# A change to a kernel

A Trainium2 kernel in Tile. Each change is traced through the code before it is run; then its result is given, and at the end why.

## The inputs

From the reference program:

~~~python
D_MODEL = 1024
BATCH = 1
SEQ = 256
DEPTH = 1
HEAD_DIM = 64
FOX_HEADS = 6
DIL_CONFIGS = ((128, 1), (512, 4), (2048, 16))
DIL_HEADS_PER_GROUP = 2
DIL_GROUPS = len(DIL_CONFIGS)
DIL_HEADS = DIL_HEADS_PER_GROUP * DIL_GROUPS
MEM_HEADS = 4
MEM_LEN = 256
FOX_W = FOX_HEADS * HEAD_DIM
DIL_W = DIL_HEADS * HEAD_DIM
MEM_W = MEM_HEADS * HEAD_DIM
N_BRANCHES = 3
QBLK = 128
DBLK = 128
T5_BUCKETS = 32
T5_MAX_EXACT = T5_BUCKETS // 2
T5_MAX_DISTANCE = 2048
N_EXPERTS = 32
TOP_K = 4
D_FF_EXPERT = D_MODEL
SWIGLU_LIMIT = 7.0
SWIGLU_ALPHA = 1.702
EBLK = 128
LN_EPS = 1e-5
DEEPNORM_ALPHA = (2 * DEPTH) ** 0.25
DEEPNORM_BETA = (8 * DEPTH) ** -0.25
OFF_FOX_QKV = 0
OFF_FOX_F = OFF_FOX_QKV + 3 * FOX_W
OFF_DIL_QKV = OFF_FOX_F + FOX_HEADS
OFF_MEM_Q = OFF_DIL_QKV + 3 * DIL_W
OFF_GATES = OFF_MEM_Q + MEM_W
D_IN = OFF_GATES + N_BRANCHES * D_MODEL
kernel_name = 'hybrid_fox_dilated_mem_moe_block'
~~~

The reference program's inputs, by name, type and shape:

~~~text
x: float32 [1, 256, 1024]
mem: float32 [1, 256, 1024]
w_in: float32 [1, 1024, 5638]
b_fgate: float32 [1, 6]
t5_bias: float32 [32, 6]
w_mem_kv: float32 [1, 1024, 512]
w_br_fox: float32 [1, 384, 1024]
w_br_dil: float32 [1, 384, 1024]
w_br_mem: float32 [1, 256, 1024]
w_out: float32 [1, 1024, 1024]
ln1_g: float32 [1, 1024]
ln1_b: float32 [1, 1024]
w_router: float32 [1, 1024, 32]
b_router: float32 [1, 32]
w_exp_in: float32 [1, 32, 1024, 2048]
b_exp_in: float32 [1, 32, 2048]
w_exp_out: float32 [1, 32, 1024, 1024]
b_exp_out: float32 [1, 32, 1024]
ln2_g: float32 [1, 1024]
ln2_b: float32 [1, 1024]
~~~

## The kernel

This version passes the check below. Parts that the changes do not touch are left out, as marked.

~~~python
import math
from contextlib import ExitStack
import numpy as np
import concourse.bass as bass
import concourse.tile as tile
from concourse import mybir
from concourse.bass import ds
from concourse._compat import with_exitstack
F32 = mybir.dt.float32
F32R = mybir.dt.float32r
BF16 = mybir.dt.bfloat16
I32 = mybir.dt.int32
AF = mybir.ActivationFunctionType
ALU = mybir.AluOpType
AX = mybir.AxisListType
PSUM = bass.MemoryType.PSUM
DRAM = bass.MemoryType.DRAM
P = 128
T = 256
D = 1024
KD = D // P
HD = 64
NE = 32
TOPK = 4
C = 64
FF = 1024
NEG = -1e30
ALPHA = 2.0 ** 0.25
EPS = 1e-5
LIMIT = 7.0
SWA = 1.702
SHIFT = 1000.0
DILS = (1, 4, 16)
GB = 2
LASTK = 2
CI, CIO, CSEL, CSUM, CUS, CI2 = 0, 128, 256, 288, 320, 448
CNU, CM, COH, CEND = 448, 704, 960, 1344
# ... lines 38 to 59 left out
def group_rows():
    g = np.zeros((3, 6), np.float32)
    for h in range(6):
        g[h // 2, h] = 1.0
    return g
@with_exitstack
def block_kernel(ctx: ExitStack, tc: tile.TileContext, x, xT, memT, w_in, b_fgate, t5, w_mem_kv, w_br, w_out,
                 ln, ln1c, w_router, b_router, w1, b1, w2, b2, cst, grp, out):
    nc = tc.nc
    kp = lambda ap: ap.rearrange("(k p) f -> p k f", p=P)
    more_, extra_ = [], []
    const = ctx.enter_context(tc.tile_pool(name="const", bufs=1))
    slots = ctx.enter_context(tc.tile_pool(name="slots", bufs=1))
    dram = ctx.enter_context(tc.tile_pool(name="dram", bufs=1, space=DRAM))
    def slot(i, k, f):
        pool = {"m": more_, "e": extra_}.get(i[0], slots)
        pool = pool[0] if isinstance(pool, list) else pool
        t = pool.tile([P, {"m0": 4096}.get(i, 1024 if i[0] == "w" else 2048)], F32, tag=i, name="slot_" + i)
        return t[:, 0:k * f].rearrange("p (k f) -> p k f", k=k)
    c2 = const.tile([P, CI2], F32, name="c2")
    ident, IOTA, SEL = c2[:, CI:CIO], c2[:, CIO:CSEL], c2[:, CSEL:CSUM]
    lnc = const.tile([P, 2, KD], F32, name="lnc")
    place = lambda i, dt, name: const.tile([P, D], dt, tag=f"zn{i}", name=name)
    gate = const.tile([P, 2, NE], F32, name="gate")
    posx = const.tile([P, 2, NE], F32, name="posx")
    gov = const.tile([P, 2, NE], F32, name="gov")
    over = const.tile([P, 1], I32, name="over")
    sel_bf = const.tile([P, NE], BF16, name="sel_bf")
    b1s = const.tile([P, 2 * FF], BF16, name="b1s")
    b2s = const.tile([P, D], BF16, name="b2s")
    lnr = const.tile([C, 512], F32R, name="lnr")
    s = const.tile([P, 2, GB, C], F32R, name="s")
    def places(b):
        for tt in range(2):
            i = nc.vector.tensor_tensor(
                s[:, tt], IOTA[:, None, 0:C].to_broadcast([P, GB, C]),
                posx[:, tt, b * GB:(b + 1) * GB, None].to_broadcast([P, GB, C]), op=ALU.is_equal)
        return i.ins
    pacc_s = ctx.enter_context(ExitStack())
    with ExitStack() as s1:
        s5 = s1.enter_context(ExitStack())
        pp = s5.enter_context(tc.tile_pool(name="pp", bufs=3, space=PSUM))
        s2 = s1.enter_context(ExitStack())
        pa = s2.enter_context(tc.tile_pool(name="pa", bufs=1, space=PSUM))
        at = s2.enter_context(tc.tile_pool(name="at", bufs=2))
        cs = at.tile([P, CEND - CI2], F32, name="cs", bufs=1)
        CONST = lambda a, b: cs[:, a - CI2:b - CI2]
        NU, MASK = CONST(CNU, CM), CONST(CM, COH)
        tab = at.tile([35, 6], F32, name="tab", bufs=1)
        bf_b = at.tile([P, 6], F32, name="bf_b", bufs=1)
        n_raw, n_w = [0], [0]
        FIRST = (("s", 3, 384), ("p", 4, 512)) * 3 + (("pT", 2, 512), ("p", 4, 512), ("pT", 2, 512))
        def split(src, hi, lo):
            k, f = src.shape[1:]
            if n_raw[0] < len(FIRST):
                tag, n, m = FIRST[n_raw[0]]
                w = at.tile([P, 2, m], F32, tag=tag, name="raw", bufs=n).rearrange("p a b -> p (a b)")[:, 0:k * f]
                w = w.rearrange("p (k f) -> p k f", k=k)
            else:
                w = slot(f"w{n_raw[0] % 4}", k, f)
            n_raw[0] += 1
            nc.sync.dma_start(w, src)
            nc.scalar.copy(hi, w)
            nc.vector.tensor_sub(lo, w, hi.bitcast(F32))
        def halves(i):
            v = [slot(i + j, KD, T).rearrange("p (s k) f -> p s k f", s=2) for j in "01"]
            return lambda u, k: v[k // 4][:, u, k % 4].bitcast(F32R), v
        def load_x(v, src, k0, k1):
            k = slice(k0 % 4, k0 % 4 + k1 - k0)
            split(src[:, k0:k1], *(v[k0 // 4][:, u, k].bitcast(F32R) for u in range(2)))
        def weights(src, ring, step=2, before=None):
            pieces = []
            k, f = src.shape[1:]
# ... lines 133 to 148 left out
        EARLY, LATE = (4, 5, 6, 7, 0, 1, 2, 3), (4, 5, 6, 7)
        def product(ps, a, b, ca, cb, ks, first=True, last=True):
            for j, k in enumerate(ks):
                for i, (u, v) in enumerate(((0, 0), (0, 1), (1, 0))):
                    nc.tensor.matmul(ps, a(u, k)[:, ca], b(v, k)[:, cb], start=first and i + j == 0,
                                     stop=last and i == 2 and j == len(ks) - 1)
        def cols(i, n=P):
            return slice(i * n, (i + 1) * n)
        def tokens(xt, w, c0, n, tt, name, ps=None):
            ps = ps or pp.tile([P, 512], F32, tag="pp", name=name)
            product(ps[:, :n], xt, w, cols(tt), slice(c0, c0 + n), range(KD))
            return ps
        def qk(xt, w, c0, n, scale, name, rev=False):
            t = at.tile([P, 3, T], F32, tag="qk", name=name, bufs=4)
            for b in range(n):
                ps = pp.tile([P, 512], F32, tag="pp", name=name)
                product(ps[:, :T], w, xt, slice(c0 + b * P, c0 + (b + 1) * P), slice(0, T), range(KD))
                if rev:
                    nc.vector.tensor_scalar_mul(t[:, b, ::-1], ps[:, :T], 0.125)
                elif scale:
                    nc.scalar.mul(t[:, b, :], ps[:, :T], 0.125)
                else:
                    nc.vector.tensor_copy(t[:, b, :], ps[:, :T])
            return t
# ... lines 173 to 178 left out
        v_m = at.tile([P, 2, 384], F32, tag="v", name="v_m", bufs=3)
        for tt in range(2):
            ps = tokens(mT, wkv, 256, 256, tt, "ps_v", pa.tile([P, 512], F32, tag="po", name="po_v") if tt else None)
# ... lines 182 to 190 left out
        CAUSAL, TURNED, ALL = ((0, 0), (1, 0), (1, 1)), ((0, 0), (0, 1), (1, 0)), ((0, 0), (0, 1), (1, 0), (1, 1))
        def rows(blocks):
            n = [sum(q == i for q, _ in blocks) * P for i in range(2)]
            return (0, n[0]), (n[0], n[0] + n[1])
        def scores(qt_, kt_, pr, blocks, name):
            sc = pa.tile([P, 2, 512], F32, tag="sc", name=name)
            for j in range(2):
                r = slice(j * HD, (j + 1) * HD)
                for q, (a, b) in enumerate(rows(blocks)):
                    nc.tensor.matmul(sc[:, j, a:b], qt_[r, pr, q * P:(q + 1) * P], kt_[r, pr, 0:b - a], start=True, stop=True)
            return sc
        def exps(sc, blocks, bias, name, s=None):
            st = at.tile([P, 3, 4], F32, tag="st", name="st_" + name, bufs=5)
            p = at.tile([P, 2, 512], F32, tag="p", name="p_" + name, bufs=4)
# ... lines 205 to 209 left out
            else:
                if s is None:
                    s = at.tile([P, 2, 384], F32, tag="s", name="s_" + name, bufs=3)
# ... lines 213 to 224 left out
        def weighted(p, blocks, sc4, v, vc, pr, name):
# ... lines 226 to 229 left out
            pT = at.tile([P, 2, 512], F32, tag="pT", name="pT_" + name, bufs=2)
            for j in range(2):
                for q, (a, b) in enumerate(rows(blocks)):
                    nc.vector.tensor_scalar_mul(p[:, j, a:b], p[:, j, a:b], sc4[:, 2 * j + q:2 * j + q + 1])
                pt = pa.tile([P, 512], F32, tag="pt", name="pt_" + name, bufs=2)
# ... lines 235 to 240 left out
            po = pa.tile([P, 512], F32, tag="po", name="po_" + name)
# ... lines 242 to 246 left out
            if blocks is TURNED:
                o = at.tile([P, T], F32, tag="o", name="o_" + name)
# ... lines 249 to 254 left out
        for pr in range(2):
            p, st = exps(scores(q_m, k_m, pr, ALL, "sc_m"), ALL, None, "m")
            rd = at.tile([P, 4], F32, tag="rd", name="rd", bufs=1)
# ... lines 258 to 261 left out
        v_f = at.tile([P, 2, 384], F32, tag="v", name="v_f", bufs=3)
        z = at.tile([P, 4, 2, 6], F32, tag="z", name="z", bufs=1)
        for tt in range(2):
# ... lines 265 to 271 left out
        logf = at.tile([P, 2, 4, NE], F32, tag="logf", name="logf", bufs=1)
        nc.gpsimd.memset(logf, 0.0)
        for tt in range(2):
# ... lines 275 to 279 left out
        pt = pa.tile([P, 512], F32, tag="po", name="po_t")
        nc.tensor.matmul(pt[0:6, :384], tab, CONST(COH, CEND)[0:35], start=True, stop=True)
        tw = at.tile([P, 2, 384], F32, tag="s", name="tw", bufs=3)[0:6, 0]
        nc.vector.tensor_copy(tw, pt[0:6, :384])
        td = dram.tile([6, 384], F32, name="td")
        nc.gpsimd.dma_start(td, tw)
        toep = at.tile([P, 6, T], F32, name="toep", bufs=1)
        toep_load = nc.gpsimd.dma_start(toep, bass.AP(tensor=td.tensor, offset=td.offset, ap=[[1, P], [384, 6], [1, T]]))
        po = pa.tile([P, 512], F32, tag="po", name="po_c")
# ... lines 289 to 291 left out
        ckf = at.tile([P, T], F32, tag="o", name="ckf")
        nc.vector.tensor_copy(ckf, po[:, 0:T])
        ckp = at.tile([P, T], BF16, name="ckp", bufs=1)
        pt = pa.tile([P, 512], F32, tag="pt", name="pt_c", bufs=2)
        for q in range(2):
            nc.tensor.transpose(pt[:, 32 * q:32 * (q + 1)], ckf[0:32, q * P:(q + 1) * P], ident[0:32, 0:32])
        cq = at.tile([P, 64], F32, tag="cq", name="cq", bufs=1)
        nc.vector.tensor_copy(cq, pt[:, 0:64])
        parts(nc.vector, ckf, ckp)
        for pr in range(3):
            dec = at.tile([P, 2, 384], F32, tag="s", name="dec", bufs=3)
            ck = pa.tile([P, 2, T], F32, tag="pt", name="pt_d", bufs=2)
# ... lines 304 to 312 left out
            rd = at.tile([P, 4], F32, tag="rd", name="rd", bufs=1)
            nc.vector.reciprocal(rd, st[:, 2])
            weighted(p, CAUSAL, rd, v_f, pr * P, pr, "f")
        def early_gate(b):
            wg = weights(w_in[f"g{2 * b}"], LATE)
            for m in range(4):
                ps = pp.tile([P, 512], F32, tag="pp", name="ps_g")
                product(ps[:, :T], wg, xTs, cols(m), slice(0, T), range(KD))
                nc.scalar.activation(gate01[:, 4 * b + m], ps[:, :T], AF.Sigmoid)
# ... lines 322 to 324 left out
        v_d = at.tile([P, 2, 384], F32, tag="v", name="v_d", bufs=3)
        dil = []
        lse = at.tile([P, 6, 12], F32, tag="lse", name="lse", bufs=1)
# ... lines 328 to 341 left out
        mg = at.tile([P, 3, 4], F32, tag="mg", name="mg", bufs=1)
# ... lines 343 to 358 left out
        TILES = {"reuse_waits": "tile"}
        s5.close()
        more_.append(ctx.enter_context(tc.tile_pool(name="more", bufs=1, **TILES)))
        p3 = s1.enter_context(tc.tile_pool(name="p3", bufs=2, side="right", **TILES))
        s3 = s1.enter_context(ExitStack())
        s4 = s1.enter_context(ExitStack())
        pg = s4.enter_context(tc.tile_pool(name="pg", bufs=1, **TILES))
        pz = s3.enter_context(tc.tile_pool(name="pz", bufs=8, space=PSUM, **TILES))
        def bank(name):
            return pz.tile([P, 512], F32, tag="z", name=name)
        zT = [place(2 + tt, F32, "zT").rearrange("p (k f) -> p k f", k=KD) for tt in range(2)]
        wsum = p3.tile([P, 2, 4, NE], F32, name="wsum", bufs=1)
        xs = p3.tile([P, 2, D], F32, name="xs", bufs=1)
        nc.gpsimd.dma_start(xs, x.rearrange("(t p) d -> p t d", p=P))
        br_b = p3.tile([P, NE], F32, name="br_b", bufs=1)
        nc.gpsimd.dma_start(br_b, b_router.partition_broadcast(P))
        wrb = p3.tile([P, 2, KD, NE], F32, name="wrb", bufs=1)
        nc.gpsimd.dma_start(wrb[:, 0], kp(w_router))
        us_bf = p3.tile([P, 2, P], BF16, name="us_bf", bufs=1)
# ... lines 378 to 381 left out
        ones = p3.tile([P, P], F32, name="ones", bufs=1)
# ... lines 383 to 386 left out
        rows_ = p3.tile([P, 2, NE], F32, name="rows_", bufs=1)
# ... lines 388 to 404 left out
        for c in range(2):
            gates = [gate01[:, 4 * b:4 * b + 4] for b in range(2)] if c == 0 else []
            for b in range(len(gates), 3):
# ... lines 408 to 412 left out
                g = pg.tile([P, 4, T], F32, tag=f"gt{b}", name=f"gt{b}", bufs=1) if b else slot("h3", 4, T)
# ... lines 414 to 416 left out
            mg_t.append(pg.tile([P, 2, 4, T], F32, tag=f"mg{c}", name=f"mg{c}", bufs=1))
# ... lines 418 to 432 left out
        py = s3.enter_context(tc.tile_pool(name="py", bufs=1, space=PSUM, side="right", **TILES))
        y = [[py.tile([P, 512], F32, tag=f"y{tt}{c}", name=f"y{tt}{c}") for c in range(2)] for tt in range(2)]
        pz = s3.enter_context(tc.tile_pool(name="pr", bufs=2, space=PSUM, **TILES))
        def bank2(name):
            return pz.tile([P, 512], F32, tag="q", name=name)
        ps = bank2("ps_w")
# ... lines 439 to 442 left out
        for k in range(KD - LASTK):
            for tt in range(2):
                for c in range(2):
                    product(y[tt][c], mgT, wo, cols(tt), cols(c, 512), (k,), k == 0, False)
        zero = p3.tile([P, NE], F32, name="zero", bufs=1)
        nc.gpsimd.memset(zero, 0.0)
        st = p3.tile([P, 2, 2, 6], F32, name="st", bufs=1)
        def turn_back(tt, k0, n):
            ps = bank("ps_z")
            for i in range(n):
                nc.tensor.transpose(ps[:, cols(i)], xs[:, tt, cols(k0 + i)], ident)
            nc.scalar.copy(zT[tt][:, k0:k0 + n], ps[:, 0:n * P].rearrange("p (a b) -> p a b", a=n))
        DVE, ACT, POOL = mybir.EngineType.DVE, mybir.EngineType.Activation, mybir.EngineType.Pool
        mask = p3.tile([P, 2, NE], BF16, name="mask", bufs=1)
        mv = [p3.tile([P, 4], F32, tag="mv", name="mv") for tt in range(2)]
        lu = [p3.tile([P, NE], F32, tag="lu", name="lu") for tt in range(2)]
        lg = [p3.tile([P, NE], F32, tag="lg", name="lg") for tt in range(2)]
        m8 = [p3.tile([P, 8], F32, tag="m8", name="m8") for tt in range(2)]
        gt = [p3.tile([P, 3, NE], F32, tag="gt", name="gt") for tt in range(2)]
        sm = [p3.tile([P, 1], F32, tag="sm", name="sm") for tt in range(2)]
        rp = [p3.tile([P, P], F32, tag="rp", name="rp") for tt in range(2)]
        most = p3.tile([P, 1], F32, name="most", bufs=1)
        pr, pl = [None, None], [None, None]
        def last_product(tt, c0, n):
            c = c0 // 512
            product(y[tt][c][:, c0 % 512:c0 % 512 + n], mgT, wo, cols(tt), slice(c0, c0 + n), range(KD - LASTK, KD), False, True)
        def residual_in(tt, c0, n):
            zt = xs[:, tt, c0:c0 + n]
            nc.vector.scalar_tensor_tensor(zt, zt, ALPHA, y[tt][c0 // 512][:, c0 % 512:c0 % 512 + n], op0=ALU.mult, op1=ALU.add)
        def half_stats(tt, c):
            nc.vector.bn_stats(st[:, tt, c], xs[:, tt, cols(c, 512)])
        def variance(tt):
            nc.vector.bn_aggr(mv[tt][:, 0:2], st[:, tt].rearrange("p a b -> p (a b)"))
            nc.vector.tensor_scalar_add(mv[tt][:, 2:3], mv[tt][:, 1:2], EPS)
            nc.scalar.sqrt(mv[tt][:, 2:3], mv[tt][:, 2:3])
        def scale(tt):
            m = mv[tt]
            nc.vector.reciprocal(m[:, 3:4], m[:, 2:3])
            nc.vector.tensor_scalar(m[:, 2:3], m[:, 0:1], m[:, 3:4], -1.0, op0=ALU.mult, op1=ALU.mult)
            nc.vector.scalar_tensor_tensor(lu[tt], rows_[:, 0], m[:, 2:3], rows_[:, 1], op0=ALU.mult, op1=ALU.add)
        def route(tt, ks):
            if ks[0] == 0:
                pr[tt] = bank2("ps_r")
            for k in ks:
                nc.tensor.matmul(pr[tt][32 * (k % 4):32 * (k % 4) + 32, 0:P], wrb[:, 0, k, :], zT[tt][:, k], start=k < 4, stop=k >= 4)
        def logits(tt):
            nc.scalar.copy(rp[tt], pr[tt][:, 0:P])
            pl[tt] = bank2("ps_l")
            nc.tensor.matmul(pl[tt][:, 0:NE], rp[tt], c2[:, CSUM:CUS], start=True, stop=True)
        def choice(tt):
            nc.vector.scalar_tensor_tensor(lg[tt], pl[tt][:, 0:NE], mv[tt][:, 3:4], lu[tt], op0=ALU.mult, op1=ALU.add)
            nc.vector.max(m8[tt], lg[tt])
            g, fourth = gt[tt], m8[tt][:, 3:4]
            nc.vector.tensor_scalar(g[:, 0], lg[tt], fourth, None, op0=ALU.is_gt, op1=ALU.add, accum_out=sm[tt])
            nc.vector.tensor_scalar(g[:, 1], lg[tt], fourth, None, op0=ALU.is_equal)
            nc.vector.tensor_tensor_scan(g[:, 2], g[:, 1], zero, sm[tt], op0=ALU.add, op1=ALU.add)
            nc.vector.scalar_tensor_tensor(g[:, 2], g[:, 2], float(TOPK), g[:, 1], op0=ALU.is_le, op1=ALU.mult)
            nc.vector.tensor_add(mask[:, tt, :], g[:, 0], g[:, 2])
        zn_hi, zn_lo = ([place(2 * i + tt, F32R, n) for tt in range(2)] for i, n in enumerate(("zn_hi", "zn_lo")))
        def normal(tt, cc, eng):
            zn, m = xs[:, tt, cc], mv[tt]
            a = nc.scalar.activation(zn_hi[tt][:, cc], zn, AF.Identity, scale=m[:, 3:4], bias=m[:, 2:3])
            nc.vector.tensor_scalar(zn, zn, m[:, 0:1], m[:, 3:4], op0=ALU.subtract, op1=ALU.mult)
            return a.ins, eng.tensor_sub(zn_lo[tt][:, cc], zn, zn_hi[tt][:, cc].bitcast(F32)).ins
        with tc.manual_schedule(engines={DVE, ACT, POOL}):
# ... lines 508 to 541 left out
            nc.tensor.matmul(ps[:, 2 * NE:3 * NE], us_bf[:, 1, :], mask[:, 0, :], start=True, stop=False)
            nc.tensor.matmul(ps[:, 2 * NE:3 * NE], us_bf[:, 1, :], mask[:, 1, :], start=False, stop=True)
            first = normal(1, cols(0, 256), nc.gpsimd)
            pos = ps[:, 0:2 * NE].rearrange("p (a b) -> p a b", a=2)
            nc.vector.scalar_tensor_tensor(posx, mask, -SHIFT, pos, op0=ALU.mult, op1=ALU.add)
            first += (places(0),)
        with ExitStack() as after:
            for i in first:
                after.enter_context(tc.issue_after(i))
            nc.vector.tensor_reduce(most, ps[:, 2 * NE:3 * NE], axis=AX.X, op=ALU.max)
            nc.vector.tensor_copy(over, most)
# ... lines 553 to 556 left out
            for tt in range(2):
                ex = p3.tile([P, NE], F32, tag="ex", name="ex")
                sx = p3.tile([P, 4], F32, tag="smx", name="smx")
                nc.vector.tensor_scalar_mul(sx[:, 0:1], m8[tt][:, 0:1], -1.0)
                nc.scalar.activation(ex, lg[tt], AF.Exp, bias=sx[:, 0:1])
                nc.vector.scalar_tensor_tensor(ex, ex, 1.0, mask[:, tt, :], op0=ALU.mult, op1=ALU.mult, accum_out=sx[:, 1:2])
                nc.vector.reciprocal(sx[:, 2:3], sx[:, 1:2])
                nc.vector.tensor_scalar_mul(gate[:, tt, :], ex, sx[:, 2:3])
            nc.vector.scalar_tensor_tensor(gov, posx, C - SHIFT, gate, op0=ALU.is_ge, op1=ALU.mult)
        s4.close()
        extra_.append(ctx.enter_context(tc.tile_pool(name="extra", bufs=1, **TILES)))
        s3.close()
        pacc = pacc_s.enter_context(tc.tile_pool(name="pacc", bufs=1, space=PSUM, side="right", **TILES))
        acc = [[pacc.tile([P, 512], F32, tag=f"acc{tt}{c}", name=f"acc{tt}{c}") for c in range(2)] for tt in range(2)]
    with ExitStack() as s1:
        p2 = s1.enter_context(tc.tile_pool(name="p2", bufs=2, side="right", **TILES))
        pw = s1.enter_context(tc.tile_pool(name="pw", bufs=1, space=PSUM, **TILES))
        xe = {}
        def gather(b):
            if b:
                places(b)
            t = p2.tile([P, KD, GB * C], F32, tag="xe", name="xe")
            for k in range(0, KD, 2):
                ps = pw.tile([P, 512], F32, tag="t", name="ps_x")
                mm = None
                for i in range(2):
                    with ExitStack() as after:
                        if mm is not None:
                            after.enter_context(tc.issue_after(mm.ins))
                        for n in range(4):
                            tt, zz = n // 2, (zn_hi, zn_lo)[n % 2]
                            mm = nc.tensor.matmul(ps[:, i * GB * C:(i + 1) * GB * C], zz[tt][:, (k + i) * P:(k + i + 1) * P],
                                                  s[:, tt].rearrange("p a b -> p (a b)"), start=n == 0, stop=n == 3)
                for i in range(2):
                    g, b_ = (lnc[:, j, k + i:k + i + 1] for j in range(2))
                    if b == 0 and k == 0:
                        nc.scalar.activation(t[:, k + i, :], ps[:, i * GB * C:(i + 1) * GB * C], AF.Identity, scale=g, bias=b_)
                    else:
                        nc.vector.tensor_scalar(t[:, k + i, :], ps[:, i * GB * C:(i + 1) * GB * C], g, b_, op0=ALU.mult,
                                                op1=ALU.add)
            xe[b] = t
        seq = [(w1, 0, u) for u in range(8)]
        for e in range(NE):
            seq += [(w1, e + 1, u) for u in range(8)] if e + 1 < NE else []
            seq += [(w2, e, u) for u in range(4)]
        turn = (("h0",), ("h1",), ("h2",), ("m0",), ("m1",), ("x0",), ("x1",), ("o0",), ("o1",), ("h3",), ("e2",), ("e0",), ("w0", "w1"), ("w2", "w3"), ("h4",), ("h5",),
                ("h6",), ("h7",), ("e1",))
        ready, n_s, n_u = [], 0, 0
        def part_of(w, e, u, h):
            if w is w1:
                return kp(w1[e])[:, u, h * FF:(h + 1) * FF]
            if e < NE - 1:
                return kp(w2[e])[:, 2 * u + h]
            k = 4 * (u % 2) + 2 * h
            return kp(w2[e])[:, k:k + 2, u // 2 * 512:(u // 2 + 1) * 512]
        def unit():
            nonlocal n_s, n_u
            if not ready:
                i = turn[n_s % len(turn)]
                n_s += 1
                w, e, u = seq[n_u]
                n = 2 if i == ("m0",) and n_u + 1 < len(seq) else 1
                if len(i) == 2:
                    halves = [slot(j, 1, 1024)[:, 0] for j in i]
                else:
                    t = slot(i[0], 2 * n, 1024)
                    halves = [t[:, j] for j in range(2 * n)]
                if seq[n_u + n - 1][:2] != (w, e) or len(i) == 2 or (w is w2 and e == NE - 1):
                    for j, h in enumerate(halves):
                        src = part_of(*seq[n_u + j // 2], j % 2)
                        nc.sync.dma_start(h.rearrange("p (k f) -> p k f", k=2) if len(src.shape) == 3 else h, src)
                elif n_u > len(seq) - 2 * len(turn):
                    for j in range(n):
                        w, e, u = seq[n_u + j]
                        nc.sync.dma_start(t[:, 2 * j:2 * j + 2],
                                          kp(w1[e])[:, u].rearrange("p (a f) -> p a f", a=2) if w is w1 else
                                          kp(w2[e])[:, 2 * u:2 * u + 2])
                elif w is w1:
                    nc.sync.dma_start(t.rearrange("p (k a) f -> p k (a f)", a=2), kp(w1[e])[:, u:u + n])
                else:
                    nc.sync.dma_start(t, kp(w2[e])[:, 2 * u:2 * u + 2 * n])
                n_u += n
                ready.extend((halves[2 * j], halves[2 * j + 1]) for j in range(n))
            return ready.pop(0)
        def inner(e):
            xt = xe[e // GB]
            s0 = (e % GB) * C
            hp = [pw.tile([P, 512], F32, tag=f"h{i}", name=f"h{i}") for i in range(2)]
            for i in range(2):
                for g in range(2):
                    f0 = i * FF + g * 512
                    nc.tensor.matmul(hp[i][g * C:(g + 1) * C, :], sel_bf[:, e:e + 1].to_broadcast([P, C]),
                                     b1s[:, f0:f0 + 512], start=True, stop=False)
            for k in range(KD):
                wt = unit()
                for i in range(2):
                    for g in range(2):
                        nc.tensor.matmul(hp[i][g * C:(g + 1) * C, :], xt[:, k, s0:s0 + C], wt[i][:, g * 512:(g + 1) * 512],
                                         start=False, stop=k == KD - 1)
            return swiglu(nc, p2, hp[0], hp[1])
        def turned(e, act):
            sg = p2.tile([P, 2, P], F32, tag="sg", name="sg", bufs=1)
            for tt in range(2):
                nc.vector.tensor_scalar(sg[:, tt], IOTA, posx[:, tt, e:e + 1], gate[:, tt, e:e + 1], op0=ALU.is_equal,
                                        op1=ALU.mult)
            ps = pw.tile([P, 512], F32, tag="t", name="ps_s")
            for tt in range(2):
                nc.tensor.transpose(ps[:, tt * P:(tt + 1) * P], sg[:, tt], ident)
            sgT = p2.tile([P, T], F32, tag="sgT", name="sgT")
            nc.scalar.copy(sgT, ps[:, :T])
            ps = pw.tile([P, 512], F32, tag="t", name="ps_a")
            for i in range(4):
                nc.tensor.transpose(ps[:, i * P:(i + 1) * P], act[:, i * P:(i + 1) * P], ident)
            actT = p2.tile([P, 4, P], F32, tag="actT", name="actT")
            nc.scalar.copy(actT, ps.rearrange("p (a b) -> p a b", a=4))
            return sgT, lambda k: actT[:, k % 4, k // 4 * C:(k // 4 + 1) * C]
        def outer(e, act):
            sgT, actT = turned(e, act)
            yp = pw.tile([P, 512], F32, tag="y", name="yp")
            for g in range(2):
                nc.tensor.matmul(yp[g * C:(g + 1) * C, :], sel_bf[:, e:e + 1].to_broadcast([P, C]),
                                 b2s[:, g * 512:(g + 1) * 512], start=True, stop=False)
            for k in range(KD):
                if k % 2 == 0:
                    wt = unit()
                for g in range(2):
                    nc.tensor.matmul(yp[g * C:(g + 1) * C, :], actT(k), wt[k % 2][:, g * 512:(g + 1) * 512], start=False,
                                     stop=k == KD - 1)
            ys = p2.tile([P, 512], F32, tag="ys", name="ys", bufs=1)
            nc.vector.tensor_copy(ys, yp)
            for tt in range(2):
                for g in range(2):
                    r = slice(g * C, (g + 1) * C)
                    nc.tensor.matmul(acc[tt][g], sgT[r, tt * P:(tt + 1) * P], ys[r, :], start=e == 0, stop=False)
        def outer_last(e, act, half):
            sgT, actT = turned(e, act)
            nc.scalar.activation(z2[:, 0, 0:1], sgT[:, 0:1], AF.Sqrt, scale=0.0)
            for g in range(2):
                yp = pw.tile([P, 512], F32, tag=("y", "h0")[g], name="yp")
                nc.tensor.matmul(yp[0:C, :], sel_bf[:, e:e + 1].to_broadcast([P, C]), b2s[:, g * 512:(g + 1) * 512], start=True,
                                 stop=False)
                for k in range(KD):
                    if k % 4 == 0:
                        wt = unit()
                    i = k % 2
                    nc.tensor.matmul(yp[i * C:(i + 1) * C, :], actT(k), wt[k // 2 % 2][:, i * 512:(i + 1) * 512], start=k == 1,
                                     stop=k >= KD - 2)
                ys = p2.tile([P, 512], F32, tag="ys", name="ys", bufs=1)
                nc.scalar.copy(ys, yp)
                for tt in range(2):
                    nc.tensor.matmul(acc[tt][g], sgT[:, tt * P:(tt + 1) * P], ys, start=False, stop=True)
                    if g == 0:
                        half(tt)
        sel_r = p2.tile([C, 8], F32R, name="sel_r", bufs=1)
        nc.gpsimd.tensor_copy(sel_r, c2[0:C, CSUM:CSUM + 8])
        def spread(r, dst):
            for i in range(2):
                for g in range(2):
                    ps = pw.tile([P, 512], F32, tag="ty"[g], name="ps_l")
                    j = 2 * (r + i) + g
                    nc.tensor.matmul(ps, sel_r[:, j:j + 1].to_broadcast([C, P]), lnr, start=True, stop=True)
                    nc.scalar.copy(dst[:, i, g * 512:(g + 1) * 512], ps)
        def residual(tt, g):
            ps = [pw.tile([P, 512], F32, tag=i, name="ps_l") for i in "ty"]
            for i in range(2):
                nc.tensor.matmul(ps[i], sel_r[:, 2 * i + g:2 * i + g + 1].to_broadcast([C, P]), lnr, start=True, stop=True)
            h = p2.tile([P, 512], F32, tag="ys", name="h_rows", bufs=1)
            zh, zl = (z[tt][:, g * 512:(g + 1) * 512].bitcast(F32) for z in (zn_hi, zn_lo))
            nc.vector.tensor_add(h, zh, zl)
            nc.vector.scalar_tensor_tensor(h, h, ALPHA, ps[0], op0=ALU.mult, op1=ALU.mult)
            nc.vector.scalar_tensor_tensor(h, ps[1], ALPHA, h, op0=ALU.mult, op1=ALU.add)
            nc.tensor.matmul(acc[tt][g], ident, h, start=False, stop=False)
        gather(0)
        acts = {0: inner(0)}
        for e in range(NE):
            if e % GB == 0 and e + GB < NE:
                gather(e // GB + 1)
            if 1 <= e <= 4:
                residual((e - 1) // 2, (e - 1) % 2)
            if e + 1 < NE:
                acts[e + 1] = inner(e + 1)
            if e == NE - 2:
                l2 = slot("x1", 2, D)
                spread(2, l2)
            if e < NE - 1:
                outer(e, acts.pop(e))
        z2 = slot("e1", 2, D)
        outp = out.rearrange("(t p) d -> p t d", p=P)
        def statistics(pool):
            return pool.tile([P, 2, 2, 6], F32, tag="st", name="st", bufs=1)
        def last_norm(pool, z, st, last):
            ts, ta = slot("h6", 4, 512), slot("w2", 2, 512)
            mv = [pool.tile([P, 4], F32, tag="mv", name="mv") for tt in range(2)]
            for tt in range(2):
                last(tt)
                nc.vector.bn_aggr(mv[tt][:, 0:2], st[:, tt].rearrange("p a b -> p (a b)"))
                nc.vector.tensor_scalar_add(mv[tt][:, 2:3], mv[tt][:, 1:2], EPS)
                nc.scalar.sqrt(mv[tt][:, 2:3], mv[tt][:, 2:3])
            for tt in range(2):
                nc.vector.reciprocal(mv[tt][:, 3:4], mv[tt][:, 2:3])
                if tt == 0:
                    nc.vector.tensor_scalar(mv[tt][:, 2:3], mv[tt][:, 0:1], mv[tt][:, 3:4], -1.0, op0=ALU.mult, op1=ALU.mult)
                for c in (1, 0):
                    cc = slice(c * 512, (c + 1) * 512)
                    t = ts[:, 2 * tt + c]
                    if tt == 0 and c:
                        t = ta[:, 0]
                        nc.scalar.activation(t, z[tt][c], AF.Identity, scale=mv[tt][:, 3:4], bias=mv[tt][:, 2:3])
                        nc.gpsimd.tensor_mul(t, t, l2[:, 0, cc])
                        nc.gpsimd.tensor_add(t, t, l2[:, 1, cc])
                    else:
                        nc.vector.scalar_tensor_tensor(t, z[tt][c], mv[tt][:, 0:1], l2[:, 0, cc], op0=ALU.subtract,
                                                       op1=ALU.mult)
                        nc.vector.scalar_tensor_tensor(t, t, mv[tt][:, 3:4], l2[:, 1, cc], op0=ALU.mult, op1=ALU.add)
                    (nc.scalar if tt == 0 and c else nc.sync).dma_start(outp[:, tt, cc], t)
        st = statistics(p2)
        with tc.manual_schedule(engines={DVE, ACT}):
            outer_last(NE - 1, acts.pop(NE - 1), lambda tt: nc.vector.bn_stats(st[:, tt, 0], acc[tt][0]))
            last_norm(p2, acc, st, lambda tt: nc.vector.bn_stats(st[:, tt, 1], acc[tt][1]))
            for tt in range(2):
                for c in range(2):
                    nc.scalar.copy(z2[:, tt, c * 512:(c + 1) * 512], acc[tt][c])
    pacc_s.close()
    n_most = nc.values_load(over[0:1, 0:1], min_val=0, max_val=T)
    with tc.If(n_most > C):
        with ExitStack() as s1:
            po = s1.enter_context(tc.tile_pool(name="po", bufs=1))
            pw = s1.enter_context(tc.tile_pool(name="pwo", bufs=1, space=PSUM))
            one1 = po.tile([1, P], F32, name="one1")
            nc.vector.memset(one1, 1.0)
            hT = slot("h5", KD, T)
            for tt in range(2):
                zz = slot("w0", 1, D)[:, 0]
                nc.vector.tensor_add(zz, zn_hi[tt].bitcast(F32), zn_lo[tt].bitcast(F32))
                for k in range(KD):
                    ps = pw.tile([P, 512], F32, tag="t", name="ps_o")
                    nc.tensor.transpose(ps[:, :P], zz[:, k * P:(k + 1) * P], ident)
                    nc.vector.tensor_scalar(hT[:, k, tt * P:(tt + 1) * P], ps[:, :P], lnc[:, 0, k:k + 1],
                                            lnc[:, 1, k:k + 1], op0=ALU.mult, op1=ALU.add)
            with tc.For_i(0, NE, 1) as e:
                wt1 = [slot(i, 1, 2 * FF)[:, 0] for i in ("h0", "h1", "h2", "h3", "h4", "e0", "o0", "o1")]
                for k in range(KD):
                    nc.sync.dma_start(wt1[k], w1[ds(e, 1)].rearrange("a (k p) f -> p (a k) f", p=P)[:, k])
                bt = slot("e2", 1, 2 * FF)[0:1, 0]
                nc.sync.dma_start(bt, b1[ds(e, 1), :])
                bt2 = slot("w1", 1, D)[0:1, 0]
                nc.sync.dma_start(bt2, b2[ds(e, 1), :])
                ge = po.tile([P, 2, 1], F32, name="ge")
                nc.vector.tensor_copy(ge, gov[:, :, ds(e, 1)])
                for tt in range(2):
                    hp = [pw.tile([P, 2, 512], F32, tag=f"h{i}", name=f"ho{i}") for i in range(2)]
# ... lines 808 to 815 left out
                    aT = po.tile([P, KD, P], F32, tag="aT", name="aT")
                    for g in range(2):
                        ps = pw.tile([P, 512], F32, tag="t", name="ps_o")
# ... lines 819 to 821 left out
                    for g in range(2):
                        wt2 = slot("m0", KD, 512)
                        nc.sync.dma_start(wt2, w2[ds(e, 1)].rearrange("a (k p) f -> p (a k) f", p=P)[:, :, g * 512:(g + 1) * 512])
                        yp = pw.tile([P, 512], F32, tag="y", name="yo")
                        nc.tensor.matmul(yp, one1, bt2[:, g * 512:(g + 1) * 512], start=True, stop=False)
                        for k in range(KD):
                            nc.tensor.matmul(yp, aT[:, k, :], wt2[:, k, :], start=False, stop=k == KD - 1)
                        nc.vector.scalar_tensor_tensor(z2[:, tt, g * 512:(g + 1) * 512], yp, ge[:, tt, 0:1],
                                                       z2[:, tt, g * 512:(g + 1) * 512], op0=ALU.mult, op1=ALU.add)
            z = [[z2[:, tt, c * 512:(c + 1) * 512] for c in range(2)] for tt in range(2)]
            st = statistics(po)
            def stats(tt):
                for c in range(2):
                    nc.vector.bn_stats(st[:, tt, c], z[tt][c])
            last_norm(po, z, st, stats)
def parts(eng, x, dst):
    eng.tensor_copy(dst, x)
    eng.tensor_sub(x[64:128], x[64:128], dst[64:128])
    eng.tensor_copy(dst[64:128], x[64:128])
    eng.tensor_sub(x[96:128], x[96:128], dst[96:128])
    eng.tensor_copy(dst[96:128], x[96:128])
def moments(nc, pool, st):
    mv = pool.tile([P, 4], F32, tag="mv", name="mv")
    nc.vector.bn_aggr(mv[:, 0:2], st.rearrange("p a b -> p (a b)"))
    nc.vector.tensor_scalar_add(mv[:, 2:3], mv[:, 1:2], EPS)
    nc.scalar.sqrt(mv[:, 2:3], mv[:, 2:3])
    nc.vector.reciprocal(mv[:, 3:4], mv[:, 2:3])
    return mv
def swiglu(nc, pool, hg, hl):
    act = pool.tile([P, hg.shape[-1]], F32, tag="sw_l", name="sw_l", bufs=1)
    nc.vector.tensor_scalar(act, hl, LIMIT, -LIMIT, op0=ALU.min, op1=ALU.max)
    nc.vector.tensor_scalar_min(hg, hg, LIMIT)
    nc.scalar.activation(hl, hg, AF.Sigmoid, scale=SWA)
    nc.vector.scalar_tensor_tensor(act, act, 1.0, hg, op0=ALU.add, op1=ALU.mult)
    nc.vector.tensor_mul(act, act, hl)
    return act
SPLITS = (("fq", 0, 384), ("fk", 384, 768), ("fv", 768, 1158), ("dq", 1158, 1542), ("dk", 1542, 1926), ("dv", 1926, 2310),
          ("mq", 2310, 2566)) + tuple((f"g{i}", 2566 + 512 * i, 3078 + 512 * i) for i in range(6))
def kernel(**inputs):
    import concourse.bacc as bacc
    from concourse.bass_utils import run_bass_kernel_spmd
    a = {k: np.asarray(v) for k, v in inputs.items()}
# ... lines 864 to 876 left out
    for name, c0, c1 in SPLITS:
        arrays["w_in_" + name] = lay(w_in[:, c0:c1].reshape(KD, P, c1 - c0).transpose(1, 0, 2))
    nc = bacc.Bacc("TRN2", target_bir_lowering=False, num_devices=1)
    t = {n: nc.dram_tensor("in_" + n, v.shape, mybir.dt.from_np(v.dtype), kind="ExternalInput").ap()
         for n, v in arrays.items()}
    out = nc.dram_tensor("out_0", (T, D), F32, kind="ExternalOutput").ap()
    with tile.TileContext(nc) as tc:
        block_kernel(tc, t["x"], t["xT"], t["memT"], {n: t["w_in_" + n] for n, _, _ in SPLITS}, t["b_fgate"], t["t5"],
                     t["w_mem_kv"], t["w_br"], t["w_out"], t["ln"], t["ln1c"],
# ... lines 886 to 889 left out
~~~

## The check

Each version is built for the chip and then run in the instruction-level simulator with its race detector on. The run must end, and the outputs must be finite and agree with the reference within bounds. A version can fail by a data race, a semaphore race, a deadlock, NaN or inf, wrong values, a read of memory that it has not written, or a refusal by the build. The simulator fills memory that was never written with NaN and refuses most reads of bytes that still belong to an earlier tile. Tile gives a tile its slot at its first write; tiles of one tag take their slots in the order in which the code first writes them, while other ready work may be reordered; a deadlock over slots is found when the kernel is built. The race detector takes semaphore waits and drains, with what follows from them, as order. Queue order serves between TensorE's matmuls and transposes, except in the row-tile case below; on another engine it does not order a compute instruction's write after an earlier compute instruction's read, whatever the distance. It also counts as data races, when nothing orders them, two engines on one PSUM bank and 32-partition quadrant, reads included; two matmuls from different row tiles of one tiling mode into one bank and quadrant; and two Pool instructions in which different Q7 cores both read or both write the same 16 partitions, the cores being counted from each operand's start partition. A wait on an engine's compute instruction covers its earlier compute instructions. Most reads of SBUF or PSUM bytes last written under another tensor's name are refused, padding included.

## Change 1, to the kernel above

~~~diff
--- before.py
+++ after.py
@@ -90,10 +90,9 @@
     lnr = const.tile([C, 512], F32R, name="lnr")
     s = const.tile([P, 2, GB, C], F32R, name="s")
     def places(b):
-        for tt in range(2):
-            i = nc.vector.tensor_tensor(
-                s[:, tt], IOTA[:, None, 0:C].to_broadcast([P, GB, C]),
-                posx[:, tt, b * GB:(b + 1) * GB, None].to_broadcast([P, GB, C]), op=ALU.is_equal)
+        i = nc.vector.tensor_tensor(
+            s, IOTA[:, None, None, 0:C].to_broadcast([P, 2, GB, C]),
+            posx[:, :, b * GB:(b + 1) * GB, None].to_broadcast([P, 2, GB, C]), op=ALU.is_equal)
         return i.ins
     pacc_s = ctx.enter_context(ExitStack())
     with ExitStack() as s1:
@@ -452,7 +451,7 @@
             for i in range(n):
                 nc.tensor.transpose(ps[:, cols(i)], xs[:, tt, cols(k0 + i)], ident)
             nc.scalar.copy(zT[tt][:, k0:k0 + n], ps[:, 0:n * P].rearrange("p (a b) -> p a b", a=n))
-        DVE, ACT, POOL = mybir.EngineType.DVE, mybir.EngineType.Activation, mybir.EngineType.Pool
+        PE, DVE, ACT, POOL = (getattr(mybir.EngineType, i) for i in ("PE", "DVE", "Activation", "Pool"))
         mask = p3.tile([P, 2, NE], BF16, name="mask", bufs=1)
         mv = [p3.tile([P, 4], F32, tag="mv", name="mv") for tt in range(2)]
         lu = [p3.tile([P, NE], F32, tag="lu", name="lu") for tt in range(2)]
@@ -572,29 +571,23 @@
         p2 = s1.enter_context(tc.tile_pool(name="p2", bufs=2, side="right", **TILES))
         pw = s1.enter_context(tc.tile_pool(name="pw", bufs=1, space=PSUM, **TILES))
         xe = {}
-        def gather(b):
-            if b:
-                places(b)
-            t = p2.tile([P, KD, GB * C], F32, tag="xe", name="xe")
-            for k in range(0, KD, 2):
-                ps = pw.tile([P, 512], F32, tag="t", name="ps_x")
-                mm = None
-                for i in range(2):
-                    with ExitStack() as after:
-                        if mm is not None:
-                            after.enter_context(tc.issue_after(mm.ins))
-                        for n in range(4):
-                            tt, zz = n // 2, (zn_hi, zn_lo)[n % 2]
-                            mm = nc.tensor.matmul(ps[:, i * GB * C:(i + 1) * GB * C], zz[tt][:, (k + i) * P:(k + i + 1) * P],
-                                                  s[:, tt].rearrange("p a b -> p (a b)"), start=n == 0, stop=n == 3)
-                for i in range(2):
-                    g, b_ = (lnc[:, j, k + i:k + i + 1] for j in range(2))
-                    if b == 0 and k == 0:
-                        nc.scalar.activation(t[:, k + i, :], ps[:, i * GB * C:(i + 1) * GB * C], AF.Identity, scale=g, bias=b_)
-                    else:
-                        nc.vector.tensor_scalar(t[:, k + i, :], ps[:, i * GB * C:(i + 1) * GB * C], g, b_, op0=ALU.mult,
-                                                op1=ALU.add)
-            xe[b] = t
+        def gather(b, tag, c, n):
+            if c == 0:
+                xe[b] = p2.tile([P, KD, GB * C], F32, tag="xe", name="xe")
+            t = xe[b]
+            ps = pw.tile([P, 512], F32, tag=tag, name="ps_x")
+            for i in range(n):
+                for m in range(4):
+                    tt, zz = m // 2, (zn_hi, zn_lo)[m % 2]
+                    nc.tensor.matmul(ps[:, i * GB * C:(i + 1) * GB * C], zz[tt][:, (c + i) * P:(c + i + 1) * P],
+                                     s[:, tt].rearrange("p a b -> p (a b)"), start=m == 0, stop=m == 3)
+            for i in range(n):
+                g, b_ = (lnc[:, j, c + i:c + i + 1] for j in range(2))
+                if i % 2 == 0:
+                    nc.scalar.activation(t[:, c + i, :], ps[:, i * GB * C:(i + 1) * GB * C], AF.Identity, scale=g, bias=b_)
+                else:
+                    nc.vector.tensor_scalar(t[:, c + i, :], ps[:, i * GB * C:(i + 1) * GB * C], g, b_, op0=ALU.mult,
+                                            op1=ALU.add)
         seq = [(w1, 0, u) for u in range(8)]
         for e in range(NE):
             seq += [(w1, e + 1, u) for u in range(8)] if e + 1 < NE else []
@@ -653,25 +646,28 @@
                     for g in range(2):
                         nc.tensor.matmul(hp[i][g * C:(g + 1) * C, :], xt[:, k, s0:s0 + C], wt[i][:, g * 512:(g + 1) * 512],
                                          start=False, stop=k == KD - 1)
-            return swiglu(nc, p2, hp[0], hp[1])
-        def turned(e, act):
+            return hp
+        def placed(e):
             sg = p2.tile([P, 2, P], F32, tag="sg", name="sg", bufs=1)
             for tt in range(2):
                 nc.vector.tensor_scalar(sg[:, tt], IOTA, posx[:, tt, e:e + 1], gate[:, tt, e:e + 1], op0=ALU.is_equal,
                                         op1=ALU.mult)
+            return sg
+        def placed_t(sg):
             ps = pw.tile([P, 512], F32, tag="t", name="ps_s")
             for tt in range(2):
                 nc.tensor.transpose(ps[:, tt * P:(tt + 1) * P], sg[:, tt], ident)
             sgT = p2.tile([P, T], F32, tag="sgT", name="sgT")
             nc.scalar.copy(sgT, ps[:, :T])
+            return sgT
+        def inner_t(act):
             ps = pw.tile([P, 512], F32, tag="t", name="ps_a")
             for i in range(4):
                 nc.tensor.transpose(ps[:, i * P:(i + 1) * P], act[:, i * P:(i + 1) * P], ident)
             actT = p2.tile([P, 4, P], F32, tag="actT", name="actT")
             nc.scalar.copy(actT, ps.rearrange("p (a b) -> p a b", a=4))
-            return sgT, lambda k: actT[:, k % 4, k // 4 * C:(k // 4 + 1) * C]
-        def outer(e, act):
-            sgT, actT = turned(e, act)
+            return lambda k: actT[:, k % 4, k // 4 * C:(k // 4 + 1) * C]
+        def outer(e, actT):
             yp = pw.tile([P, 512], F32, tag="y", name="yp")
             for g in range(2):
                 nc.tensor.matmul(yp[g * C:(g + 1) * C, :], sel_bf[:, e:e + 1].to_broadcast([P, C]),
@@ -684,12 +680,13 @@
                                      stop=k == KD - 1)
             ys = p2.tile([P, 512], F32, tag="ys", name="ys", bufs=1)
             nc.vector.tensor_copy(ys, yp)
+            return ys
+        def scatter(e, ys, sgT):
             for tt in range(2):
                 for g in range(2):
                     r = slice(g * C, (g + 1) * C)
                     nc.tensor.matmul(acc[tt][g], sgT[r, tt * P:(tt + 1) * P], ys[r, :], start=e == 0, stop=False)
-        def outer_last(e, act, half):
-            sgT, actT = turned(e, act)
+        def outer_last(e, actT, sgT, half):
             nc.scalar.activation(z2[:, 0, 0:1], sgT[:, 0:1], AF.Sqrt, scale=0.0)
             for g in range(2):
                 yp = pw.tile([P, 512], F32, tag=("y", "h0")[g], name="yp")
@@ -725,21 +722,37 @@
             nc.vector.tensor_add(h, zh, zl)
             nc.vector.scalar_tensor_tensor(h, h, ALPHA, ps[0], op0=ALU.mult, op1=ALU.mult)
             nc.vector.scalar_tensor_tensor(h, ps[1], ALPHA, h, op0=ALU.mult, op1=ALU.add)
-            nc.tensor.matmul(acc[tt][g], ident, h, start=False, stop=False)
-        gather(0)
-        acts = {0: inner(0)}
-        for e in range(NE):
-            if e % GB == 0 and e + GB < NE:
-                gather(e // GB + 1)
-            if 1 <= e <= 4:
-                residual((e - 1) // 2, (e - 1) % 2)
-            if e + 1 < NE:
-                acts[e + 1] = inner(e + 1)
-            if e == NE - 2:
-                l2 = slot("x1", 2, D)
-                spread(2, l2)
-            if e < NE - 1:
-                outer(e, acts.pop(e))
+            return lambda: nc.tensor.matmul(acc[tt][g], ident, h, start=False, stop=False)
+        with tc.manual_schedule(engines={PE, DVE, ACT}):
+            for i in range(4):
+                gather(0, "ty"[i % 2], 2 * i, 2)
+            hp = inner(0)
+            act = swiglu(nc, p2, *hp)
+            actT = inner_t(act)
+            places(1)
+            gather(1, "h0", 0, 4)
+            later = None
+            for e in range(NE - 1):
+                b = (e + 3) // GB
+                if e % GB and b < NE // GB:
+                    places(b)
+                sg = placed(e)
+                hp = inner(e + 1)
+                if later:
+                    later()
+                    later = None
+                sgT = placed_t(sg)
+                act = swiglu(nc, p2, *hp)
+                ys = outer(e, actT)
+                actT = inner_t(act)
+                if b < NE // GB:
+                    gather(b, "h0", 0 if e % GB else 4, 4)
+                scatter(e, ys, sgT)
+                if 1 <= e <= 4:
+                    later = residual((e - 1) // 2, (e - 1) % 2)
+                if e == NE - 3:
+                    l2 = slot("x1", 2, D)
+                    spread(2, l2)
         z2 = slot("e1", 2, D)
         outp = out.rearrange("(t p) d -> p t d", p=P)
         def statistics(pool):
@@ -770,8 +783,8 @@
                         nc.vector.scalar_tensor_tensor(t, t, mv[tt][:, 3:4], l2[:, 1, cc], op0=ALU.mult, op1=ALU.add)
                     (nc.scalar if tt == 0 and c else nc.sync).dma_start(outp[:, tt, cc], t)
         st = statistics(p2)
-        with tc.manual_schedule(engines={DVE, ACT}):
-            outer_last(NE - 1, acts.pop(NE - 1), lambda tt: nc.vector.bn_stats(st[:, tt, 0], acc[tt][0]))
+        with tc.manual_schedule(engines={PE, DVE, ACT}):
+            outer_last(NE - 1, actT, placed_t(placed(NE - 1)), lambda tt: nc.vector.bn_stats(st[:, tt, 0], acc[tt][0]))
             last_norm(p2, acc, st, lambda tt: nc.vector.bn_stats(st[:, tt, 1], acc[tt][1]))
             for tt in range(2):
                 for c in range(2):
@@ -849,8 +862,8 @@
     return mv
 def swiglu(nc, pool, hg, hl):
     act = pool.tile([P, hg.shape[-1]], F32, tag="sw_l", name="sw_l", bufs=1)
+    nc.vector.tensor_scalar_min(hg, hg, LIMIT)
     nc.vector.tensor_scalar(act, hl, LIMIT, -LIMIT, op0=ALU.min, op1=ALU.max)
-    nc.vector.tensor_scalar_min(hg, hg, LIMIT)
     nc.scalar.activation(hl, hg, AF.Sigmoid, scale=SWA)
     nc.vector.scalar_tensor_tensor(act, act, 1.0, hg, op0=ALU.add, op1=ALU.mult)
     nc.vector.tensor_mul(act, act, hl)
~~~

### Trace

1. The hunks.
- `places`: two DVE instructions become one over all of `s`, `[P, 2, GB, C]`; reads `IOTA`, `posx`.
- `PE` name added.
- `gather(b, tag, c, n)`: one PSUM tile of tag "t", "y" or "h0" per call, `n` chunks of 128 columns; even `i` evacuated on ScalarE, odd on VectorE; `issue_after` removed; writes `xe`.
- `inner` returns `hp`; `turned` is split into `placed`, `placed_t`, `inner_t` (tags "sg", "t", "sgT", "actT").
- `scatter` is split from `outer` ("ys", `acc`).
- `residual` defers its matmul; the loop is rewritten under `manual_schedule` for PE, DVE, ACT.
- The last block adds PE to the manual schedule.
- `swiglu`: two lines swap.

2. `places`. The operands have three free dimensions, (2, 2, 64); the SBUF page describes the operand encoding as a 4-D layout. `IOTA` has steps (0, 0, 1), `posx` (32, 1, 0). Both inputs start at partition 0, in one quadrant. `s[:, tt, g, c]` receives the same comparison as before. The output is still `F32R`.

3. Which group `s` holds at each gather. `places(0)` runs earlier; `gather(0, ...)` writes chunks 0-1, 2-3, 4-5, 6-7. `places(1)`, then `gather(1, "h0", 0, 4)` writes chunks 0-3.
- e=0: b=1, no `places`, `gather(1, "h0", 4, 4)` completes group 1. `inner(1)` reads `xe[0]`.
- e=1: b=2, `places(2)` follows the last gather of group 1; `inner(2)` reads the complete `xe[1]`; chunks 0-3 of group 2.
- e=2: b=2, chunks 4-7; `inner(3)` reads `xe[1]`. e=3: `inner(4)` reads `xe[2]`.
- e=27, 28: b=15 both halves. e=29: b=16, skipped; `inner(30)` reads `xe[15]`; e=30: `inner(31)` likewise.
Every chunk is written before its reader. Four chunks are 4 × 128 = 512 columns, exactly one bank.

4. Slots of "xe" (`bufs=2`). `xe[2]` is first written at the end of e=1; the last reader of `xe[0]` is `inner(1)` at e=0, earlier in code. No cycle here.

5. Several accumulation groups in one bank. The PSUM page warns that a second `first_mm` clears an open group's bits. Was `issue_after` what kept the groups apart? It is removed; now PE follows the code order under `manual_schedule`, m=0..3 of group i end before `start` of group i+1, and matmuls start and complete in program order. `start` clears bits, not data, so finished columns stay.

6. ScalarE and VectorE on one gather bank. `nc.scalar.activation(t[:, c + i, :], ps[...])` for i=0, 2 and `nc.vector.tensor_scalar(...)` for i=1, 3 read one `ps`, all four quadrants. The check counts two readers as a race unless a wait orders them. Both accesses name the same tile `ps`, and Tile serializes pairs of engines on one bank within a tensor; the manual schedule fixes order and is not a `tile_critical` block. The chain ACT, DVE, ACT, DVE runs in code order, so its waits point backward only.

7. `swiglu`. New order: DVE `tensor_scalar_min(hg, hg, LIMIT)`, DVE reads `hl` into `act`, ACT writes `hl` from `hg`, DVE reads `hg`, DVE reads `hl`. The write to `hl` still follows the read of `hl` in code, a tracked write after read. ACT reading `hg` and the DVE reading `hg` share tile and bank and are serialized as in step 6. The clamp of `hl` does not use `hg`, so values hold.

8. Single-slot tags, one trip at e=2.
- "h0": `inner(3)`, freed after `swiglu`, then `gather`, then `inner(4)`; all in code order. Before the loop: `inner(0)`, `swiglu`, `gather(1, "h0")`.
- "t": `ps_s`, `ps_a`, then `ps_l` of `residual`, each read out before the next is written.
- "y": `yp`, copied to `ys`, then `ps_l`.
- "sw_l": `act` is read by `inner_t(act)` in the same trip, before the next `swiglu`.
- "actT" (2 slots): `outer(e, actT)` uses the tile of expert e before `inner_t` makes e+1.
- "ys": `ys`, `scatter`, then `h_rows` at the end of trip e; `later()` reads it in trip e+1 after `inner`, before `outer` writes the next `ys`. Residuals of e=1..4 fire in trips 2..5, covering (0,0), (0,1), (1,0), (1,1). All follow `scatter(0, ...)` with `start=e == 0`.
PSUM use is t, h0, h1, y and four `acc` banks: 8, no new tag.

9. Weight stream. Consumption is `inner(0)`, then `inner(e+1)`, `outer(e)`, ending in `outer_last`; this matches `seq`. Total units: 32 × 12 = 384. A turn of 19 entries gives 20 units: h0..h2 units 0-2, m0 3-4, m1 5, x0 6, x1 7, o0 8, o1 9, h3 10, e2 11, e0 12, w0/w1 13, w2/w3 14, h4 15, h5 16, h6 17, h7 18, e1 19. 384 = 19 × 20 + 4, so the last turn has units 380-383 in h0, h1, h2, m0, with `n = 1` since `n_u + 1 < len(seq)` fails.

10. `l2 = slot("x1", 2, D)` moves from e=30 to the end of e=29. Does a weight unit take "x1" while `l2` lives? The last "x1" unit is 360 + 7 = 367. After trip e the count is 8 + 12(e+1); after e=29 it is 368, so units 0..367 are consumed. Unit 367 is `(w2, 29, 3)`, read in `outer(29, ...)` before `spread(2, l2)`. Units 368-383 use o0 onward and never "x1" (387 > 383). `l2` stays until `last_norm`, with no unit of margin. `z2` on "e1" follows unit 379, the last of `outer(30)`; `ts` on "h6" (377) and `ta` on "w2" (374) are also clear.

11. Row tiles. `scatter` writes `acc[tt][0]` from rows 0-63 and `acc[tt][1]` from rows 64-127: different banks. `spread` uses rows 0-63 into "t" and "y", new tiles that wait on the readers of the previous ones. The deferred 128-row matmul into `acc[tt][g]` and `outer_last`'s are of another tiling mode than the 64-row ones. In `outer_last`, `start=k == 1` opens partitions 64-127, other quadrants than the bias matmul; PE code order keeps k=0, 1, 2 in sequence.

12. Last block. `actT` after e=30 is expert 31's; `placed_t(placed(31))` builds its `sgT` after `sg` of 30 was transposed. DMAs on the sync queue wait for slots whose readers precede them in code. How `manual_schedule` treats PE beyond fixing order, the Trainium skill does not say; no printed dependency points forward.

13. Weighing. No slot cycle, unwritten read or wrong index was found. The riskiest new access is the alternating ScalarE and VectorE read of one gather bank, closed by both reading the single tile `ps = pw.tile([P, 512], F32, tag=tag, name="ps_x")`. Next is `l2` on "x1", closed by the count 367. The version should pass; a race or a build deadlock are the remaining risks.

Verdict before the run: it passes the check (chance of passing: 77 in 100).

### Result

The version passed the check. It also gave the right result on a Trainium2 chip.

## Why change 1 passed

A near version read memory that it had not written, or went out of bounds:

~~~text
RuntimeError: Attempt to read data for sbuf tensor xe_2938 (id: 307) accessed memory that's potentially conflicting with
  - xs_1543 (line 370, id: 174)
~~~

From that version to this one:

~~~diff
--- before.py
+++ after.py
@@ -730,8 +730,11 @@
             act = swiglu(nc, p2, *hp)
             actT = inner_t(act)
+            places(1)
+            gather(1, "h0", 0, 4)
             later = None
             for e in range(NE - 1):
-                if e % GB == 0 and e + GB < NE:
-                    places(e // GB + 1)
+                b = (e + 3) // GB
+                if e % GB and b < NE // GB:
+                    places(b)
                 sg = placed(e)
                 hp = inner(e + 1)
@@ -743,6 +746,6 @@
                 ys = outer(e, actT)
                 actT = inner_t(act)
-                if e // GB + 1 < NE // GB:
-                    gather(e // GB + 1, "h0", e % GB * 4, 4)
+                if b < NE // GB:
+                    gather(b, "h0", 0 if e % GB else 4, 4)
                 scatter(e, ys, sgT)
                 if 1 <= e <= 4:
~~~

The weakest place is the order between the two half gathers of a group and the first `inner` that reads the group. `inner(e)` reads `xt = xe[e // GB]` over all eight chunks, and the loop calls `inner(e + 1)` before the `gather` of the same trip. A group must therefore be complete one trip early. The lines `places(1)`, `gather(1, "h0", 0, 4)` and `b = (e + 3) // GB` give that lead: group 1 gets chunks 0-3 before the loop and 4-7 at e=0, ahead of `inner(2)` at e=1; group 15 is filled at e=27 and 28, ahead of `inner(30)` at e=29.

The near version has `gather(e // GB + 1, "h0", e % GB * 4, 4)`: chunks 0-3 of group 1 at e=0, chunks 4-7 only at the end of e=1. `inner(2)` at e=1 reads `xt[:, k, s0:s0 + C]` for k=4..7 before they are written. The message refuses a read of `xe_2938` over bytes tied to `xs_1543`; `xe[0]` is complete before `inner(0)`, so the first "xe" tile read unwritten is `xe[1]`, the first use of the second "xe" slot, on space that `xs` held in `p3`, also `side="right"`.

The rule comes from the check, and the message applies it: most reads of bytes last written under another tensor's name are refused. The ordering comes from the code. The near version on a chip: not run.

The trace in hindsight. The forecast was right. Step 3 decided it: it ran `b = (e + 3) // GB` for e=0, 1, 2, 3 and 27 to 30 and found every chunk written before its reader. Step 13 ranked the shared gather bank and `l2` on "x1" as riskiest and left out the gather lead, which is what the near version broke. Steps 5, 11 and 12 assumed that `manual_schedule` holds PE to code order, and step 6 that Tile orders the two readers under it; the pass, with right values and no race reported, shows that the order obtained was safe, and the build settles the deadlock doubt. Step 3's "`places(0)` runs earlier" rests on a printed line.

To carry over. When a gather into one tile is split across loop trips and its reader is pipelined one trip ahead, list for the first trips which chunks are written before each read in code order. Where the `gather` stands after the reader in the trip, the last part must be written at the latest in the trip before the first reader.
